# A change to a kernel

A Trainium2 kernel in raw Bass. Each change is traced through the code before it is run; then its result is given, and at the end why.

## The inputs

From the reference program:

~~~python
D_MODEL = 1024
BATCH = 1
SEQ = 1024
DEPTH = 2
POOL_WIDTH = 512
POOL_WINDOWS = (2, 4, 8, 16)
POOL_GROUP = POOL_WIDTH // len(POOL_WINDOWS)
CONV_WIDTH = 512
CONV_K = 3
AB_IN = 2 * POOL_WIDTH + 4 * CONV_WIDTH
AB_MIX = POOL_WIDTH + CONV_WIDTH
MLA_HEADS = 16
QK_NOPE = 64
QK_ROPE = 32
V_HEAD = 64
Q_LORA = 768
KV_LORA = 256
QK_HEAD = QK_NOPE + QK_ROPE
MLA_WIDTH = MLA_HEADS * V_HEAD
C_IN = Q_LORA + KV_LORA + QK_ROPE + MLA_WIDTH
ROPE_THETA = 10000.0
Q_BLOCK = 128
EPS = 1e-6
N_EVEN = (DEPTH + 1) // 2
N_ODD = DEPTH // 2
kernel_name = "hybrid_pool_shortconv_mla_trunk"
_drawn_inputs = setup_inputs
def setup_inputs(seed: int = 0) -> dict:
    key = jax.random.key(seed)
    ks = jax.random.split(key, 17)
    nrm = jax.random.normal
    f32 = jnp.float32
    x = nrm(ks[0], (BATCH, SEQ, D_MODEL), f32)
    offset = jax.random.randint(ks[1], (BATCH, 1), 0, 1024, dtype=jnp.int32)
    positions = (offset + jnp.arange(SEQ, dtype=jnp.int32)[None, :]).astype(jnp.int32)
    return {
        "x": x,
        "positions": positions,
        "norm_ab": 1.0 + 0.02 * nrm(ks[2], (N_EVEN, D_MODEL), f32),
        "w_in_ab": nrm(ks[3], (N_EVEN, D_MODEL, AB_IN), f32) * D_MODEL ** -0.5,
        "pool_w": nrm(ks[4], (N_EVEN, len(POOL_WINDOWS), POOL_GROUP, POOL_GROUP), f32) * POOL_GROUP ** -0.5,
        "pool_scale": 1.0 + 0.1 * nrm(ks[5], (N_EVEN, POOL_WIDTH), f32),
        "conv_w": nrm(ks[6], (N_EVEN, CONV_K, CONV_WIDTH), f32) * CONV_K ** -0.5,
        "w_out_ab": nrm(ks[7], (N_EVEN, AB_MIX, D_MODEL), f32) * AB_MIX ** -0.5,
        "norm_c": 1.0 + 0.02 * nrm(ks[8], (N_ODD, D_MODEL), f32),
        "w_in_c": nrm(ks[9], (N_ODD, D_MODEL, C_IN), f32) * D_MODEL ** -0.5,
        "q_lat_norm": 1.0 + 0.02 * nrm(ks[10], (N_ODD, Q_LORA), f32),
        "w_uq": nrm(ks[11], (N_ODD, Q_LORA, MLA_HEADS * QK_HEAD), f32) * Q_LORA ** -0.5,
        "kv_lat_norm": 1.0 + 0.02 * nrm(ks[12], (N_ODD, KV_LORA), f32),
        "w_ukv": nrm(ks[13], (N_ODD, KV_LORA, MLA_HEADS * (QK_NOPE + V_HEAD)), f32) * KV_LORA ** -0.5,
        "q_head_norm": 1.0 + 0.02 * nrm(ks[14], (N_ODD, QK_HEAD), f32),
        "k_head_norm": 1.0 + 0.02 * nrm(ks[15], (N_ODD, QK_HEAD), f32),
        "w_out_c": nrm(ks[16], (N_ODD, MLA_WIDTH, D_MODEL), f32) * MLA_WIDTH ** -0.5,
    }
def setup_inputs(seed=0):
    import zlib
    import numpy as np
    out = dict(_drawn_inputs(seed))
    spreads = {}
    factors = {'norm_ab': 3.122,
     'norm_c': 8.0,
     'q_lat_norm': 8.0,
     'kv_lat_norm': 8.0,
     'q_head_norm': 8.0,
     'k_head_norm': 8.0}
    for name, (base, spread) in spreads.items():
        noise = np.random.default_rng([zlib.crc32(name.encode()), seed]).standard_normal(out[name].shape)
        drawn = base * np.exp(spread * noise) if base else spread * noise
        out[name] = __import__('jax').numpy.asarray(drawn.astype(out[name].dtype))
    for name, factor in factors.items():
        out[name] = (out[name] * factor).astype(out[name].dtype)
    return out
~~~

## The kernel

This version passes the check below. Parts that the changes do not touch are left out, as marked.

~~~python
from contextlib import ExitStack
import concourse.bass as bass
import numpy as np
from concourse import mybir
F32 = mybir.dt.float32
F32R = mybir.dt.float32r
I32 = mybir.dt.int32
ACT = mybir.ActivationFunctionType
ALU = mybir.AluOpType
AX_X = mybir.AxisListType.X
P = 128
BANK = 512
S = 1024
D = 1024
NT = S // P
NK = D // P
# ... lines 17 to 21 left out
HEADS, NOPE, ROPE, VH = 16, 64, 32, 64
QKH = NOPE + ROPE
HALF = ROPE // 2
Q_LORA, KV_LORA = 768, 256
KQ, KKV = Q_LORA // P, KV_LORA // P
Q_COLS = HEADS * QKH
KV_COLS = HEADS * (NOPE + VH)
# ... lines 29 to 32 left out
SCALE = float(QKH) ** -0.5
MASKED = -1e30
PAIRS = HEADS // 2
# ... lines 36 to 41 stand in the diff
    def __call__(self, ins):
        self.n += 1
# ... lines 44 to 52 left out
def three_passes(nc, out, w_hi, w_lo, a_hi, a_lo, first, last):
    nc.tensor.matmul(out, w_hi, a_hi, start=first, stop=False)
    nc.tensor.matmul(out, w_hi, a_lo, start=False, stop=False)
    return nc.tensor.matmul(out, w_lo, a_hi, start=False, stop=last)
def phase(nc, name):
    ctx = ExitStack()
    def sb(n, shape, dt=F32):
        return ctx.enter_context(nc.sbuf_tensor(f"{name}_{n}", shape, dt))
    def ps(n, shape):
        return ctx.enter_context(nc.psum_tensor(f"{name}_{n}", shape, F32))
    def sem(n):
        return ctx.enter_context(nc.semaphore(f"{name}_{n}"))
    return ctx, sb, ps, sem
def constants(nc, ident, mask):
    ctx, sb, ps, sem = phase(nc, "const")
# ... lines 68 to 83 left out
def mixers(nc, x, gamma, w_in, pool_w, pool_scale, conv_w, ident, act_hi, act_lo, y, w_out, w_next, w_next_in):
    ctx, sb, ps, sem = phase(nc, "mix")
    with ctx:
        w = sb("w", [P, 2, NK, P])
        w_hi = sb("w_hi", [P, 2, NK, P], F32R)
        w_lo = sb("w_lo", [P, 2, NK, P], F32R)
# ... lines 90 to 111 left out
        proj = ps("proj", [P, 2, S])
# ... lines 113 to 118 left out
        turned, act_high, act_done = sem("turned"), sem("act_high"), sem("act_done")
        small = [sem(f"small{n}") for n in range(3)]
        hi_done, lo_done, proj_ready, evacuated = sem("hi_done"), sem("lo_done"), sem("proj_ready"), sem("evacuated")
# ... lines 122 to 124 left out
        dest = [u, za, hb, bb, cb, zb]
        w_rows = w_in.rearrange("(k p) n -> p k n", p=P)
        with nc.Block() as block:
            @block.sync
            def _(sp):
# ... lines 130 to 134 left out
                def load(m, j, col):
                    sp.wait_ge(lo_done, m + 1)
                    sp.dma_start(w[:, j % 2], w_rows[:, :, col]).then_inc(w_loaded[j % 2], 16)
                for j in range(2, 6):
                    load(j, j, slice(j * MIX, j * MIX + P))
                for k in range(NK):
                    sp.dma_start(w_next[:, k, :], w_out[k * P:(k + 1) * P, :]).then_inc(w_next_in[k], 16)
                with sp.Fori(1, GROUPS) as g:
                    for j in range(6):
                        load(6 * g + j, j, bass.ds(sp.snap(g * P + j * MIX), P))
            @block.gpsimd
# ... lines 146 to 151 stand in the diff
                def square(t):
                    act.wait_ge(x_in[t], 16)
                    if t:
                        act.wait_ge(squared, t)
                    nc.scalar.activation(squares[:], x_sb[:, t, :], ACT.Square,
                                         accum_out=ss[:, t:t + 1]).then_inc(squared, 1)
                def act_tile(t):
                    act.wait_ge(turned, t + 1)
                    nc.scalar.activation(act_hi[:, :, t * P:(t + 1) * P], tp[:, t % 2], ACT.Copy).then_inc(act_high, 1)
# ... lines 161 to 166 left out
                def high(m):
                    act.wait_ge(w_loaded[m % 2], 16 * (m // 2 + 1))
                    act.wait_ge(proj_ready, m + 1)
# ... lines 170 to 184 stand in the diff
                    if 1 <= m < N - 1:
                        high(m + 1)
# ... lines 187 to 189 left out
                    nc.scalar.activation(dest[m % 6][:], proj[:, m % 2], ACT.Silu if m % 6 in (1, 5) else ACT.Copy
                                         ).then_inc(evacuated, 1)
                    if m % 6 == 0:
                        nc.scalar.activation(pw_hi[:], pw[:, m // 6], ACT.Copy).then_inc(pw_high, 1)
            @block.vector
            def _(dve):
                link = Chain(dve, chain)
                def low(m):
                    dve.wait_ge(hi_done, m + 1)
                    nc.vector.tensor_tensor(w_lo[:, m % 2], w[:, m % 2], f32(w_hi[:, m % 2]),
                                            ALU.subtract).then_inc(lo_done, 1)
# ... lines 201 to 208 stand in the diff
                def norm(t):
                    nc.vector.scalar_tensor_tensor(xn[:, t % 2], x_sb[:, t, :], rstd[:, t:t + 1], gam[:],
                                                   ALU.mult, ALU.mult).then_inc(normed, 1)
                def act_low(t):
                    dve.wait_ge(act_high, t + 1)
# ... lines 214 to 232 stand in the diff
                def pool_sums(g):
                    win = WINDOWS[g]
                    src, n = u, 0
                    step = 1
                    while step < win:
                        dst = sums[:, n % 2]
                        link(nc.vector.tensor_tensor(dst[:, step:], src[:, step:], src[:, :S - step], ALU.add))
                        link(nc.vector.tensor_copy(dst[:, :step], src[:, :step]))
                        src, n, step = dst, n + 1, 2 * step
# ... lines 242 to 249 left out
                    nc.vector.tensor_tensor(d_lo[:], other, f32(d_hi[:]), ALU.subtract).then_inc(d_ready, 1)
# ... lines 251 to 279 left out
                def transpose(t):
                    pe.wait_ge(normed, t + 1)
                    pe.wait_ge(act_done, t + 1)
                    for k in range(NK):
                        last = nc.tensor.transpose(tp[:, t % 2, k], xn[:, t % 2, k * P:(k + 1) * P], ident[:])
                    last.then_inc(turned, 1)
# ... lines 286 to 324 left out
class Weights:
    def __init__(self, nc, keep, name):
        self.nc = nc
        self.w = keep.enter_context(nc.sbuf_tensor(f"{name}_w", [P, 2, NK, P], F32))
        self.w_hi = keep.enter_context(nc.sbuf_tensor(f"{name}_w_hi", [P, 2, NK, P], F32R))
        self.w_lo = keep.enter_context(nc.sbuf_tensor(f"{name}_w_lo", [P, 2, NK, P], F32R))
        self.w_loaded = [keep.enter_context(nc.semaphore(f"{name}_w_loaded{n}")) for n in range(2)]
        self.hi_done = keep.enter_context(nc.semaphore(f"{name}_hi_done"))
        self.lo_done = keep.enter_context(nc.semaphore(f"{name}_lo_done"))
    def load(self, sp, w_in, m, slot, col):
        sp.wait_ge(self.lo_done, m + 1)
        sp.dma_start(self.w[:, slot], w_in.rearrange("(k p) n -> p k n", p=P)[:, :, col]).then_inc(
            self.w_loaded[slot], 16)
    def high(self, act, m, proj_ready=None):
# ... lines 339 to 341 left out
        self.nc.scalar.activation(self.w_hi[:, m % 2], self.w[:, m % 2], ACT.Copy).then_inc(self.hi_done, 1)
    def low(self, dve, m):
        dve.wait_ge(self.hi_done, m + 1)
        self.nc.vector.tensor_tensor(self.w_lo[:, m % 2], self.w[:, m % 2], f32(self.w_hi[:, m % 2]),
                                     ALU.subtract).then_inc(self.lo_done, 1)
def output_projection(nc, name, features, res_dram, dest, w, w_hi, w_lo, w_in, norm=None, following=None):
    ctx, sb, ps, sem = phase(nc, name)
    with ctx:
        a_hi = sb("a_hi", [P, 2, NK, P], F32R)
# ... lines 351 to 357 stand in the diff
        stored = [sem(f"stored{n}") for n in range(SLOTS)]
        if norm:
            gamma, ident, act_hi, act_lo = norm
            gam = sb("gamma", [P, D])
# ... lines 362 to 370 left out
            turned, act_high, act_done = sem("turned"), sem("act_high"), sem("act_done")
        with nc.Block() as block:
            @block.sync
            def _(sp):
                def load(t):
                    n = t % SLOTS
                    sp.dma_start(res[:, n, :], res_dram[t * P:(t + 1) * P, :]).then_inc(res_in[n], 16)
# ... lines 378 to 395 left out
            def _(act):
                if norm:
                    act.dma_start(gam[:], gamma.to_broadcast([P, D])).then_inc(gamma_in, 16)
                def split_features(t):
                    act.wait_ge(projected, t + 1)
                    nc.scalar.activation(a_hi[:, t % 2], features[:, :, t * P:(t + 1) * P],
                                         ACT.Copy).then_inc(a_high, 1)
                split_features(0)
# ... lines 404 to 418 stand in the diff
                        following[1].high(act, t - 2)
            @block.vector
            def _(dve):
                dve.sem_inc(added, 2)
                if following:
                    dve.sem_inc(following[1].lo_done, 2)
                def low_features(t):
                    dve.wait_ge(a_high, t + 1)
                    nc.vector.tensor_tensor(a_lo[:, t % 2], features[:, :, t * P:(t + 1) * P],
                                            f32(a_hi[:, t % 2]), ALU.subtract).then_inc(a_done, 1)
                low_features(0)
                for k in range(NK):
# ... lines 431 to 443 stand in the diff
                    if norm:
                        one = slice(t, t + 1)
                        dve.wait_ge(squared, t + 1)
                        link(nc.vector.tensor_scalar(ms[:, one], ss[:, one], 1.0 / D, EPS, ALU.mult, ALU.add))
# ... lines 448 to 453 stand in the diff
                                                ALU.subtract).then_inc(act_done, 1)
                    if following and t in (2, 3):
                        following[1].low(dve, t - 2)
            @block.tensor
            def _(pe):
                def transpose(t):
                    pe.wait_ge(normed, t + 1)
                    if t:
                        pe.wait_ge(act_done, t)
                    for k in range(NK):
                        last = nc.tensor.transpose(tp[:, k], xn[:, k * P:(k + 1) * P], ident[:])
                    last.then_inc(turned, 1)
                pe.sem_inc(projected, 2)
                for t in range(NT):
                    pe.wait_ge(a_done, t + 1)
                    pe.wait_ge(added, t + 1)
                    for k in range(NK):
                        if t == 0:
                            pe.wait_ge(w_done, k + 1)
                        if norm and t and k == NK - 2:
                            transpose(t - 1)
                        for c in range(2):
                            cols = slice(c * BANK, (c + 1) * BANK)
# ... lines 477 to 486 stand in the diff
        gam = sb("gam", [P, KQ + KKV])
        squares = sb("squares", [P, S])
        sq = sb("sq", [P, 2, S])
        krt = sb("krt", [P, S])
# ... lines 491 to 501 left out
        kr = sb("kr", [P, NT, ROPE])
# ... lines 503 to 509 stand in the diff
        small_in = [sem(f"small_in{n}") for n in range(3)]
        proj_ready, evacuated = sem("proj_ready"), sem("evacuated")
# ... lines 512 to 514 left out
        LAT = KQ + KKV
        N = LAT + 1 + NK
        with nc.Block() as block:
            @block.sync
            def _(sp):
# ... lines 520 to 522 left out
                for k in range(KKV):
                    sp.dma_start(w_next[:, k, :], w_ukv[k * P:(k + 1) * P, :]).then_inc(w_next_in[k], 16)
# ... lines 525 to 529 left out
            def _(pool):
# ... lines 531 to 534 left out
                for n, m in enumerate([1, 2, 3, 4, 5, 7]):
                    if n:
                        pool.wait_ge(summed, n)
                    pool.wait_ge(squared, m + 1)
                    total = sq[:, 0 if m < KQ else 1, :]
# ... lines 540 to 552 stand in the diff
                act.wait_ge(gam_in[1], 16)
                for m in range(N):
                    if 1 <= m < N - 1:
                        weights.high(act, m + 1, proj_ready)
                    act.wait_ge(proj_ready, m + 3)
                    src = proj[:, m % 2]
                    if m < LAT:
# ... lines 560 to 567 left out
                        nc.scalar.activation(sq_dst, src, ACT.Square).then_inc(squared, 1)
# ... lines 569 to 575 left out
            def _(dve):
# ... lines 577 to 617 left out
                link(nc.vector.tensor_tensor(k_rope[:, :, :HALF], prod[:, 0], prod[:, 1], ALU.subtract))
                link(nc.vector.tensor_tensor(k_rope[:, :, HALF:], prod[:, 2], prod[:, 3], ALU.add))
                for m in range(LAT + 6, N):
# ... lines 621 to 637 stand in the diff
                    tile(LAT + j, j % 2)
                pe.wait_ge(ones_set, 1)
                pe.wait_ge(summed, LAT - 2)
# ... lines 641 to 655 left out
def _two_pi_parts():
# ... lines 657 to 659 left out
        parts.append(float(np.floor(rest / unit) * unit))
        rest -= parts[-1]
# ... lines 662 to 668 stand in the diff
        STEPS = 2 * NT
        def shared(name, like, blocks, dt):
            return nc.alloc_sbuf_tensor_at(name, [P, blocks, Q_COLS], dt, offset=like)
        at = -(-nc.sbuf_base // 32) * 32
# ... lines 673 to 678 left out
        RING = 4
# ... lines 680 to 701 left out
        projected, squared, v_done = sem("projected"), sem("squared"), sem("v_done")
# ... lines 703 to 708 stand in the diff
        half = KV_COLS // 2
# ... lines 710 to 730 left out
        def rms(n):
            return rms_qkv[:, 1 if n < NT else 0, n % NT:n % NT + 1]
        with nc.Block() as block:
            @block.sync
# ... lines 735 to 756 stand in the diff
                    if n >= 2:
# ... lines 758 to 766 stand in the diff
                    act.wait_ge(w_kv_in[k], 16)
                    for c in range(2):
                        cols = slice(c * half, (c + 1) * half)
                        nc.scalar.activation(w_kv_hi[:, k, cols], w_kv[:, k, cols], ACT.Copy).then_inc(kv_high, 1)
                for n in range(STEPS):
                    if n + 1 < STEPS:
                        split_features(n + 1)
                    if n == NT:
                        for k in range(EARLY, KQ):
                            act.wait_ge(uq_in[k], 16)
                            nc.scalar.activation(late_hi[:, k - EARLY, :], late[:, k - EARLY, :],
                                                 ACT.Copy).then_inc(uq_high, 1)
                    act.wait_ge(projected, n + 3)
# ... lines 780 to 785 left out
                    if n < NT:
                        if n >= 2:
                            act.wait_ge(v_stored[n % 2], 16 * (n // 2))
                        kv = out[:, n % 2].rearrange("p b c -> p (b c)").rearrange("p (h d) -> p h d", h=HEADS)
                        nc.scalar.activation(v[:, n % 2], kv[:, :, NOPE:], ACT.Copy, scale=rms(n)).then_inc(v_done, 1)
                        if n >= RING:
                            act.wait_ge(x_stored[n % RING], 16 * (n // RING))
                        nc.scalar.activation(x[:, n % RING, :, :NOPE], kv[:, :, :NOPE], ACT.Copy,
                                             scale=rms(n)).then_inc(k_done, 1)
# ... lines 795 to 800 stand in the diff
                def low_features(n):
                    dve.wait_ge(a_high, n + 1)
                    src, ks = features(n)
                    nc.vector.tensor_tensor(a_lo[:, n % 2, ks], src, f32(a_hi[:, n % 2, ks]),
                                            ALU.subtract).then_inc(a_done, 1)
                low_features(0)
                for k in range(KKV):
                    for c in range(2):
                        cols = slice(c * half, (c + 1) * half)
                        dve.wait_ge(kv_high, 2 * k + c + 1)
                        nc.vector.tensor_tensor(w_kv_lo[:, k, cols], w_kv[:, k, cols], f32(w_kv_hi[:, k, cols]),
                                                ALU.subtract).then_inc(kv_done, 1)
# ... lines 813 to 882 left out
            def _(pe):
# ... lines 884 to 906 left out
                with pe.Fori(NT // 2, NT) as i:
                    for e in range(2):
                        pe.wait_ge(k_done, NT + 1 + e)
                        pe.wait_ge(scaled, 2 * i + e - 1)
# ... lines 911 to 922 stand in the diff
        neg_max = sb("neg_max", [P, 2, NT])
        total = sb("total", [P, 2, NT])
        inv = sb("inv", [P, 2, NT])
        probs = [[sb(f"probs{c}{e}", [P, 4, (c + 1) * BANK]) for e in range(2)] for c in range(2)]
        pt_hi = sb("pt_hi", [P, 3, BANK], F32R)
        pt_lo = sb("pt_lo", [P, 3, BANK], F32R)
        o_part = sb("o_part", [P, BANK])
        carrier = sb("carrier", [P, 4])
        o_sum = sb("o_sum", [P, 2, BANK])
# ... lines 932 to 938 stand in the diff
        t_high = sem("t_high")
# ... lines 940 to 950 left out
        def is_head(h, n):
            return isinstance(h, int) and h == n
# ... lines 953 to 958 left out
        def slot(h, p):
# ... lines 960 to 971 left out
        def walk(w, Fori):
# ... lines 973 to 1001 left out
            def scores_0(h, e, pair, new_head=True):
# ... lines 1003 to 1006 left out
                w.product(h, e, 0, 0)
                w.turn(h, e, 0, 3)
# ... lines 1009 to 1017 stand in the diff
                    w.gating(h - 1, 1 - e, 1, pair)
# ... lines 1019 to 1055 left out
        class Idle:
# ... lines 1057 to 1059 left out
            def tile(self, h, e, p): pass
            def finish_tiles(self): pass
            def turn(self, h, e, c, j): pass
            def product(self, h, e, c, j): pass
            def output(self, h, e, c): pass
            def gating(self, h, e, c, pair): pass
        def block_cols(c, j):
            return slice(max(0, j - 4 * c) * P, BANK)
        with nc.Block() as block:
            @block.sync
            def _(sp):
# ... lines 1071 to 1083 stand in the diff
                    first = [sp.snap(pair * 2 * width) for _, _, width in parts]
                    sp.wait_ge(s_ready, 20 * pair - 14)
                    load(0, first[0])
                    load(1, first[1])
# ... lines 1088 to 1090 left out
            def _(pool):
# ... lines 1092 to 1098 left out
                    def tile(self, h, e, p):
                        if not is_head(h, 0):
                            pool.wait_ge(gated, 2 * h + (-1, -1, -1, 0, 0, 0, 1, 1)[p])
                        if p >= 2:
                            self.normalise(h, e, p - 2)
                        elif p == 0 and not is_head(h, 0):
                            self.normalise(h - 1, 1 - e, 6)
                            self.normalise(h - 1, 1 - e, 7)
# ... lines 1107 to 1124 left out
                pool.sem_inc(gated, 2)
                walk(Pool(), pool.Fori)
            @block.scalar
            def _(act):
                class Act(Idle):
                    def turn_part(self, n, which, sl, at, e):
                        for c in range(2):
# ... lines 1132 to 1136 left out
                            nc.scalar.activation(t_hi[e][which][0:QKH, cols], s_ps[0:QKH, sl, cols], ACT.Copy,
                                                 scale=1.0 if which else gqk[0:QKH, 1:2]).then_inc(t_high, 1)
                    def turn_q(self, h, e):
                        self.turn_part(2 * h, 0, slot_q(h), ring_q(h), e)
# ... lines 1141 to 1147 stand in the diff
                    def exponentials(self, h, e, p):
                        act.wait_ge(s_free, ring(h, p) + 3)
# ... lines 1150 to 1153 left out
                    def tile(self, h, e, p):
                        if p:
                            self.exponentials(h, e, p - 1)
                        elif not is_head(h, 0):
                            self.exponentials(h - 1, 1 - e, 7)
# ... lines 1159 to 1171 left out
            def _(dve):
                class Dve(Idle):
# ... lines 1174 to 1188 left out
                    def inverse(self, h, e, p, at=None):
# ... lines 1190 to 1192 left out
                        i = TILES[p]
                        nc.vector.reciprocal(inv[:, e, i:i + 1], total[:, e, i:i + 1]).then_inc(inv_done, 1)
                    def tile(self, h, e, p):
                        at = ring(h, p)
                        if p >= 2:
                            self.inverse(h, e, p - 2, at)
                        elif p == 0 and not is_head(h, 0):
                            self.inverse(h - 1, 1 - e, 6, at)
                        else:
                            dve.wait_ge(s_ready, at + 1)
                            nc.vector.memset(carrier[:, 2 * e + p:2 * e + p + 1], 0.0)
                        i = TILES[p]
                        n = (i + 1) * P
                        nc.vector.tensor_tensor_reduce(probs[i // 4][e][:, i % 4, :n], scores(h, p, 0, n),
                                                       mask[:, S - n:], -SCALE, 3e38, ALU.add, ALU.min,
                                                       neg_max[:, e, i:i + 1]).then_inc(s_free, 1)
                        if p == 0 and not is_head(h, 0):
                            self.inverse(h - 1, 1 - e, 7)
# ... lines 1211 to 1213 left out
                    def turn(self, h, e, c, j):
                        n, cols = 4 * c + j, block_cols(c, j)
                        dve.wait_ge(pt_high, 12 * h + n + 1)
                        nc.vector.tensor_tensor(pt_lo[:, n % 3, cols], pt_ps[:, n % 3, cols],
                                                f32(pt_hi[:, n % 3, cols]), ALU.subtract).then_inc(pt_low, 1)
# ... lines 1219 to 1223 left out
                dve.sem_inc(s_free, 2)
                dve.sem_inc(pt_low, 3)
                dve.sem_inc(o_summed, 1)
                walk(Dve(), dve.Fori)
            @block.tensor
# ... lines 1229 to 1235 stand in the diff
                                                       stage[:, t, e * QKH:(e + 1) * QKH], ident[:])
                            if t == NT // 2 - 1:
# ... lines 1238 to 1243 left out
                    def tile(self, h, e, p):
                        if p == 0:
                            pe.wait_ge(s_free, ring_k(h) + 3)
                        pe.wait_ge(s_free, ring(h, p) + (-1 if alone(h, p) else 1))
                        q_hi, q_lo = t_hi[e][0], t_lo[e][0]
                        k_hi, k_lo = t_hi[e][1], t_lo[e][1]
                        i = TILES[p]
                        qs = slice(i * P, (i + 1) * P)
                        for kc in range(i // 4 + 1):
                            ks = slice(kc * BANK, min((kc + 1) * BANK, (i + 1) * P))
                            last = three_passes(nc, scores(h, p, ks.start, ks.stop), q_hi[0:QKH, qs], q_lo[0:QKH, qs],
                                                k_hi[0:QKH, ks], k_lo[0:QKH, ks], True, True)
                        last.then_inc(s_ready, 1)
# ... lines 1257 to 1265 left out
                    def product(self, h, e, c, j):
                        n, cols = 4 * c + j, block_cols(c, j)
                        pe.wait_ge(pt_low, 12 * h + n + 4)
                        if j == 0:
                            pe.wait_ge(v_low, h + 1)
                            pe.wait_ge(o_summed, 2 * h + c + 1)
                        nc.tensor.matmul(o_ps[:, cols], v2[e][:, j, :], pt_hi[:, n % 3, cols],
                                         start=(j == 0), stop=False)
                        nc.tensor.matmul(o_ps[:, cols], v2[e][:, j, :], pt_lo[:, n % 3, cols], start=False,
                                         stop=(j == 4 * c + 3)).then_inc(pv_done, 1)
                walk(Pe(), pe.Fori)
def a_pair(h, e):
    return (h - e + 2) // 2
def hybrid_trunk(nc, x, positions, norm_ab, w_in_ab, pool_w, pool_scale, conv_w, w_out_ab, norm_c, w_in_c,
                 q_lat_norm, w_uq, kv_lat_norm, w_ukv, q_head_norm, k_head_norm, w_out_c, out):
    x1_d = nc.dram_tensor("x1_scratch", [S, D], F32, kind="Internal").ap()
    q_d = nc.dram_tensor("q_scratch", [S, Q_COLS], F32, kind="Internal").ap()
    k_d = nc.dram_tensor("k_scratch", [S, Q_COLS], F32, kind="Internal").ap()
    v_d = nc.dram_tensor("v_scratch", [S, HEADS * VH], F32, kind="Internal").ap()
    with ExitStack() as keep:
        def sb(n, shape, dt=F32, ctx=keep):
            return ctx.enter_context(nc.sbuf_tensor(n, shape, dt))
        ident = sb("ident", [P, P])
        mask = sb("mask", [P, S])
        gqk = sb("gqk", [P, 2])
        rms_qkv = sb("rms_qkv", [P, 2, NT])
        k_rope_ss = sb("k_rope_ss", [P, NT])
        k_rope = sb("k_rope", [P, NT, ROPE])
        q_tab = sb("q_tab", [P, 4, NT, HALF])
        BIG = NK * S * 4
        base = -(-nc.sbuf_base // 32) * 32
        sb("arena01", [P, 2, NK, S])
        w_out0_in = [keep.enter_context(nc.semaphore(f"w_out0_in{k}")) for k in range(NK)]
# ... lines 1299 to 1305 stand in the diff
            sb("arena23", [P, 2, NK, S], F32, layers)
            w_out0, w_out0_lo = big(0, "w_out0"), big(0, "w_out0_lo", F32R)
            features, act1_lo = big(2, "features"), big(2, "act1_lo", F32R)
            act1_hi = big(3, "act1_hi", F32R)
# ... lines 1310 to 1317 stand in the diff
            w_kv = nc.alloc_sbuf_tensor_at("w_kv", [P, KKV, KV_COLS], F32, offset=w_kv_at)
# ... lines 1319 to 1329 stand in the diff
          "w_in_c", "q_lat_norm", "w_uq", "kv_lat_norm", "w_ukv", "q_head_norm", "k_head_norm", "w_out_c"]
# ... lines 1331 to 1343 left out
~~~

## The check

Each version is built for the chip and then run in the instruction-level simulator with its race detector on. The run must end, and the outputs must be finite and agree with the reference within bounds. A version can fail by a data race, a semaphore race, a deadlock, NaN or inf, wrong values, a read of memory that it has not written, or a refusal by the build. The simulator fills memory that was never written with NaN and refuses most reads of bytes that still belong to an earlier tile.

## Change 1, to the kernel above

~~~diff
--- before.py
+++ after.py
@@ -36,6 +36,8 @@
 TILES = (0, 1, 2, 3, 7, 6, 5, 4)
 def f32(ap):
     return ap.bitcast(F32)
+def by_tile(dram):
+    return dram.rearrange("(t p) c -> p t c", p=P)
 class Chain:
     def __init__(self, eng, sem, base=0):
         self.eng, self.sem, self.base, self.n = eng, sem, base, 0
@@ -146,6 +148,9 @@
             def _(pool):
                 nc.gpsimd.iota(count[:], pattern=[[1, max(WINDOWS)]], base=1, channel_multiplier=0,
                                allow_small_or_imprecise_dtypes=True).then_inc(counted, 1)
+                for m in range(2):
+                    pool.wait_ge(hi_done, m + 1)
+                    nc.gpsimd.tensor_tensor(w_lo[:, m], w[:, m], f32(w_hi[:, m]), ALU.subtract).then_inc(lo_done, 1)
             @block.scalar
             def _(act):
                 act.dma_start(gam[:], gamma.to_broadcast([P, D])).then_inc(gamma_in, 16)
@@ -170,15 +175,13 @@
                     nc.scalar.activation(w_hi[:, m % 2], w[:, m % 2], ACT.Copy).then_inc(hi_done, 1)
                 act.sem_inc(evacuated, 2)
                 high(0)
+                act_tile(0)
                 high(1)
-                square(4)
-                act_tile(0)
-                square(5)
-                act_tile(1)
-                square(6)
-                act_tile(2)
+                for t in range(1, 4):
+                    act_tile(t)
+                    square(t + 3)
                 square(7)
-                for t in range(3, NT):
+                for t in range(4, NT):
                     act_tile(t)
                 act.wait_ge(small[0], 16)
                 for m in range(N):
@@ -201,8 +204,8 @@
                 dve.sem_inc(lo_done, 2)
                 dve.sem_inc(mixed, 1)
                 dve.sem_inc(act_done, 2)
-                def statistics(half):
-                    ts = slice(half * NT // 2, (half + 1) * NT // 2)
+                def statistics(first, end):
+                    ts = slice(first, end)
                     dve.wait_ge(squared, ts.stop)
                     link(nc.vector.tensor_scalar(ms[:, ts], ss[:, ts], 1.0 / D, EPS, ALU.mult, ALU.add))
                     rsqrt(nc, link, rstd[:, ts], tmp[:, ts], ms[:, ts])
@@ -214,19 +217,20 @@
                     cols = slice(t * P, (t + 1) * P)
                     nc.vector.tensor_tensor(act_lo[:, :, cols], tp[:, t % 2], f32(act_hi[:, :, cols]),
                                             ALU.subtract).then_inc(act_done, 1)
-                statistics(0)
+                statistics(0, 2)
                 dve.wait_ge(gamma_in, 16)
                 norm(0)
                 norm(1)
-                low(0)
+                statistics(2, 4)
                 for t in range(NT):
-                    if t == 1:
-                        low(1)
                     act_low(t)
-                    if t == 2:
-                        statistics(1)
-                    if t + 2 < NT:
-                        norm(t + 2)
+                    if t == 3:
+                        statistics(4, NT)
+                        norm(4)
+                    if t >= 3 or t < 2:
+                        nxt = t + 2
+                        if nxt < NT:
+                            norm(nxt)
                 dve.wait_ge(counted, 1)
                 dve.wait_ge(small[1], 16)
                 dve.wait_ge(small[2], 16)
@@ -351,7 +355,7 @@
         a_lo = sb("a_lo", [P, 2, NK, P], F32R)
         SLOTS = 3
         res = sb("res", [P, SLOTS, D])
-        out = ps("out", [P, 2, D])
+        out = following[2] if following else ps("out", [P, 2, D])
         res_in = [sem(f"res_in{n}") for n in range(SLOTS)]
         w_high, w_done, a_high, a_done = sem("w_high"), sem("w_done"), sem("a_high"), sem("a_done")
         projected, added = sem("projected"), sem("added")
@@ -404,15 +408,17 @@
                 for k in range(NK):
                     act.wait_ge(w_in[k], 16)
                     nc.scalar.activation(w_hi[:, k, :], w[:, k, :], ACT.Copy).then_inc(w_high, 1)
+                split_features(1)
                 for t in range(NT):
-                    if t + 1 < NT:
-                        split_features(t + 1)
                     if norm:
                         act.wait_ge(added, t + 3)
                         if t:
                             act.wait_ge(squared, t)
                         nc.scalar.activation(squares[:], res[:, t % SLOTS, :], ACT.Square,
                                              accum_out=ss[:, t:t + 1]).then_inc(squared, 1)
+                    if t + 2 < NT:
+                        split_features(t + 2)
+                    if norm:
                         act.wait_ge(turned, t + 1)
                         nc.scalar.activation(act_hi[:, :, t * P:(t + 1) * P], tp[:], ACT.Copy).then_inc(act_high, 1)
                     if following and t in (2, 3):
@@ -431,13 +437,12 @@
                     dve.wait_ge(w_high, k + 1)
                     nc.vector.tensor_tensor(w_lo[:, k, :], w[:, k, :], f32(w_hi[:, k, :]),
                                             ALU.subtract).then_inc(w_done, 1)
+                low_features(1)
                 if norm:
                     link = Chain(dve, scalars)
                     dve.wait_ge(gamma_in, 16)
                 for t in range(NT):
                     n = t % SLOTS
-                    if t + 1 < NT:
-                        low_features(t + 1)
                     dve.wait_ge(res_in[n], 16 * (t // SLOTS + 1))
                     dve.wait_ge(projected, t + 3)
                     nc.vector.tensor_tensor(res[:, n, :], out[:, t % 2, :], res[:, n, :], ALU.add).then_inc(added, 1)
@@ -448,6 +453,9 @@
                         rsqrt(nc, link, rstd[:, one], tmp[:, one], ms[:, one])
                         nc.vector.scalar_tensor_tensor(xn[:], res[:, n, :], rstd[:, one], gam[:],
                                                        ALU.mult, ALU.mult).then_inc(normed, 1)
+                    if t + 2 < NT:
+                        low_features(t + 2)
+                    if norm:
                         dve.wait_ge(act_high, t + 1)
                         cols = slice(t * P, (t + 1) * P)
                         nc.vector.tensor_tensor(act_lo[:, :, cols], tp[:], f32(act_hi[:, :, cols]),
@@ -477,10 +485,19 @@
                             last = three_passes(nc, out[:, t % 2, cols], a_hi[:, t % 2, k], a_lo[:, t % 2, k],
                                                 w_hi[:, k, cols], w_lo[:, k, cols], k == 0, k == NK - 1)
                     last.then_inc(projected, 1)
-                if norm:
-                    transpose(NT - 1)
+                if following:
+                    early, ps_next = following[1], following[2]
+                    pe.wait_ge(act_done, NT // 2)
+                    for m in range(2):
+                        pe.wait_ge(early.lo_done, m + 3)
+                        pe.wait_ge(added, NT + 1 + m)
+                        for k in range(NK):
+                            if m and k == 3:
+                                transpose(NT - 1)
+                            three_passes(nc, ps_next[:, m, :BANK], early.w_hi[:, m, k], early.w_lo[:, m, k],
+                                         act_hi[:, k, :BANK], act_lo[:, k, :BANK], k == 0, k == NK - 1)
 def latent_projection(nc, w_in, positions, q_lat_g, kv_lat_g, q_head_g, k_head_g, ident, act_hi, act_lo,
-                      latent, gate, rms_qkv, q_tab, k_rope, k_rope_ss, weights, w_ukv, w_next, w_next_in):
+                      latent, gate, rms_qkv, q_tab, k_rope, k_rope_ss, weights, proj, w_ukv, w_next, w_next_in):
     ctx, sb, ps, sem = phase(nc, "lat")
     with ctx:
         w_hi, w_lo, lo_done = weights.w_hi, weights.w_lo, weights.lo_done
@@ -503,7 +520,6 @@
         ktab = sb("ktab", [P, 4, NT, HALF])
         prod = sb("prod", [P, 4, NT, HALF])
         kr2 = sb("kr2", [P, NT, ROPE])
-        proj = ps("proj", [P, 2, S])
         small_ps = ps("small", [P, BANK])
         turned_ps = ps("turned", [P, NT, ROPE])
         gam_in = [sem("gam_in0"), sem("gam_in1")]
@@ -540,13 +556,13 @@
                     nc.gpsimd.tensor_tensor(total, total, squares[:], ALU.add).then_inc(summed, 1)
             @block.scalar
             def _(act):
+                act.sem_inc(evacuated, 2)
                 with nc.allow_non_contiguous_dma(reason="a few scalars per channel or token"):
                     act.dma_start(gam[:, :KQ], q_lat_g.rearrange("(k p) -> p k", p=P)).then_inc(gam_in[0], 16)
                     act.dma_start(gam[:, KQ:], kv_lat_g.rearrange("(k p) -> p k", p=P)).then_inc(gam_in[1], 16)
                     act.dma_start(pos_i[:], positions.rearrange("(t p) -> p t", p=P)).then_inc(small_in[0], 16)
                 act.dma_start(head_g[:, 0], q_head_g[:, NOPE:].to_broadcast([P, ROPE])).then_inc(small_in[1], 16)
                 act.dma_start(head_g[:, 1], k_head_g[:, NOPE:].to_broadcast([P, ROPE])).then_inc(small_in[2], 16)
-                act.sem_inc(evacuated, 2)
                 act.wait_ge(reduced, 2)
                 nc.scalar.activation(trig[:], red[:], ACT.Sin).then_inc(trig_done, 1)
                 act.wait_ge(gam_in[0], 16)
@@ -621,17 +637,19 @@
                     weights.low(dve, m)
             @block.tensor
             def _(pe):
-                def tile(m, slot):
+                def tile(m, slot, chunks=range(2)):
                     pe.wait_ge(lo_done, m + 3)
                     pe.wait_ge(evacuated, m + 1)
-                    for c in range(2):
+                    for c in chunks:
                         for k in range(NK):
                             cols = slice(c * BANK, (c + 1) * BANK)
                             last = three_passes(nc, proj[:, slot, cols], w_hi[:, slot, k], w_lo[:, slot, k],
                                                 act_hi[:, k, cols], act_lo[:, k, cols], k == 0, k == NK - 1)
                     last.then_inc(proj_ready, 1)
                 pe.sem_inc(proj_ready, 2)
-                with pe.Fori(0, LAT // 2) as i:
+                for m in range(2):
+                    tile(m, m, (1,))
+                with pe.Fori(1, LAT // 2) as i:
                     for e in range(2):
                         tile(2 * i + e, e)
                 for j in range(3):
@@ -662,7 +680,7 @@
     return parts + [float(np.float32(rest))]
 TWO_PI = _two_pi_parts()
 def head_projections(nc, w_kv, w_kv_lo, w_kv_at, w_kv_in, w_uq, latent, rms_qkv, q_tab, k_rope, k_rope_ss,
-                     q_head_g, k_head_g, gqk, q_d, k_d, v_d, q_stored):
+                     q_head_g, k_head_g, gqk, q_d, k_d, v_d, q_stored, stages, loaded):
     ctx, sb, ps, sem = phase(nc, "heads")
     with ctx:
         EARLY = KQ - 2
@@ -703,6 +721,7 @@
         k_done = sem("k_done")
         chain, reduced, scaled = sem("chain"), sem("reduced"), sem("scaled")
         turned, multiplied, half_read = sem("turned"), sem("multiplied"), sem("half_read")
+        q_first, q_copied = sem("q_first"), sem("q_copied")
         x_stored = [sem(f"x_stored{e}") for e in range(RING)]
         g_in, g_made = [sem("g_in0"), sem("g_in1")], sem("g_made")
         v_stored = [sem(f"v_stored{e}") for e in range(2)]
@@ -735,22 +754,32 @@
             def _(sp):
                 for k in range(EARLY):
                     sp.dma_start(uq[:, k, :], w_uq[k * P:(k + 1) * P, :]).then_inc(uq_in[k], 16)
+                with nc.allow_non_contiguous_dma(reason="a few scalars per channel"):
+                    sp.dma_start(gqk[0:QKH, 0:1], q_head_g.rearrange("a d -> d a")).then_inc(g_in[0], 16)
+                    sp.dma_start(gqk[0:QKH, 1:2], k_head_g.rearrange("a d -> d a")).then_inc(g_in[1], 16)
                 for n in range(STEPS):
                     t, e = n % NT, n % 2
+                    if n == STEPS - 1:
+                        for slot in range(RING):
+                            sp.wait_ge(x_stored[slot], 16 * len(range(slot, STEPS - 1, RING)))
+                        for slot in range(2):
+                            sp.wait_ge(v_stored[slot], 16 * (NT // 2))
+                        sp.wait_ge(projected, STEPS + 2)
+                        k_st, q_st, v_st = (stages[name] for name in "kqv")
+                        sp.dma_start(k_st[:], by_tile(k_d)[:, :, :2 * QKH]).then_inc(loaded["k"], 16)
+                        sp.dma_start(q_st[:, :NT - 1], by_tile(q_d)[:, :NT - 1, :2 * QKH]).then_inc(q_first, 16)
+                        sp.dma_start(v_st[:], by_tile(v_d)[:, :, :2 * VH]).then_inc(loaded["v"], 16)
                     sp.wait_ge(turned, n + 1 + (n == STEPS - 1))
                     dest, flat = k_d if n < NT else q_d, x[:, n % RING].rearrange("p h d -> p (h d)")
                     if n == STEPS - 1:
-                        for part, done in ((slice(0, 2 * QKH), q_stored[0]), (slice(2 * QKH, Q_COLS), q_stored[1])):
-                            sp.dma_start(dest[t * P:(t + 1) * P, part], flat[:, part]).then_inc(done, 16)
+                        sp.dma_start(dest[t * P:(t + 1) * P, :], flat).then_inc(q_stored, 16)
                         continue
                     sp.dma_start(dest[t * P:(t + 1) * P, :], flat).then_inc(x_stored[n % RING], 16)
                     if n < NT:
                         sp.dma_start(v_d[t * P:(t + 1) * P, :],
                                      v[:, e].rearrange("p h d -> p (h d)")).then_inc(v_stored[e], 16)
-                for e in range(RING):
-                    sp.wait_ge(x_stored[e], 16 * len(range(e, STEPS - 1, RING)))
-                for e in range(2):
-                    sp.wait_ge(v_stored[e], 16 * (NT // 2))
+                sp.wait_ge(q_first, 16)
+                sp.sem_inc(loaded["q"], 16)
             @block.scalar
             def _(act):
                 def split_features(n):
@@ -758,9 +787,6 @@
                         act.wait_ge(projected, n + 1)
                     src, ks = features(n)
                     nc.scalar.activation(a_hi[:, n % 2, ks], src, ACT.Copy).then_inc(a_high, 1)
-                with nc.allow_non_contiguous_dma(reason="a few scalars per channel"):
-                    act.dma_start(gqk[0:QKH, 0:1], q_head_g.rearrange("a d -> d a")).then_inc(g_in[0], 16)
-                    act.dma_start(gqk[0:QKH, 1:2], k_head_g.rearrange("a d -> d a")).then_inc(g_in[1], 16)
                 act.sem_inc(k_done, 2)
                 split_features(0)
                 for k in range(KKV):
@@ -795,6 +821,10 @@
                     if 1 <= n <= EARLY:
                         act.wait_ge(uq_in[n - 1], 16)
                         nc.scalar.activation(uq_hi[:, n - 1, :], uq[:, n - 1, :], ACT.Copy).then_inc(uq_high, 1)
+                act.wait_ge(turned, STEPS + 1)
+                nc.scalar.activation(stages["q"][:, NT - 1], x[:, (STEPS - 1) % RING, :2].rearrange("p h d -> p (h d)"),
+                                     ACT.Copy).then_inc(q_copied, 1)
+                act.wait_ge(q_copied, 1)
             @block.vector
             def _(dve):
                 link = Chain(dve, chain)
@@ -911,12 +941,11 @@
                         step(2 * i + e, e, KQ, 3, uq_ready,
                              lambda k, cc: uq_hi[:, k, cc] if k < EARLY else late_hi[:, k - EARLY, cc],
                              lambda k, cc: uq_lo[:, k, cc] if k < EARLY else late_lo[:, k - EARLY, cc])
-def attention(nc, q_d, k_d, v_d, q_stored, gqk, ident, mask, gate, w_out, w_next, w_next_in):
+def attention(nc, q_d, k_d, v_d, q_stored, gqk, stages, loaded, ident, mask, gate, w_out, w_next, w_next_in):
     ctx, sb, ps, sem = phase(nc, "att")
     with ctx:
-        q_st = sb("q_st", [P, NT, 2 * QKH])
-        k_st = sb("k_st", [P, NT, 2 * QKH])
-        v_st = sb("v_st", [P, NT, 2 * VH])
+        sb("stages_place", [P, NT, 2 * (QKH + QKH + VH)])
+        q_st, k_st, v_st = (stages[name] for name in "qkv")
         t_hi = [[sb(f"{n}t_hi{e}", [P, S], F32R) for n in "qk"] for e in range(2)]
         t_lo = [[sb(f"{n}t_lo{e}", [P, S], F32R) for n in "qk"] for e in range(2)]
         v2 = [sb(f"v2{e}", [P, NT, 2 * VH], F32R) for e in range(2)]
@@ -932,7 +961,6 @@
         s_ps = ps("s_ps", [P, 2, S])
         pt_ps = ps("pt_ps", [P, 3, BANK])
         o_ps = ps("o_ps", [P, BANK])
-        loaded = [sem(f"loaded_{n}") for n in "qkv"]
         s_ready = sem("s_ready")
         s_free = sem("s_free")
         half_ready = sem("half_ready")
@@ -1009,9 +1037,9 @@
                 w.product(h, e, 0, 1)
                 w.tile(h + 1, 1 - e, 1)
                 w.product(h, e, 0, 2)
-                w.product(h, e, 0, 3)
                 if new_head:
                     w.turn_k(h + 2, e)
+                w.product(h, e, 0, 3)
                 w.output(h, e, 0)
                 w.tile(h + 1, 1 - e, 2)
                 if not is_head(h, 0):
@@ -1071,13 +1099,9 @@
                 parts = ((q_st, q_d, QKH), (k_st, k_d, QKH), (v_st, v_d, VH))
                 def load(n, first):
                     dst, src, width = parts[n]
-                    view = src.rearrange("(t p) c -> p t c", p=P)
-                    sp.dma_start(dst[:], view[:, :, bass.ds(first, 2 * width)]).then_inc(loaded[n], 16)
-                load(1, 0)
-                sp.wait_ge(q_stored[0], 16)
-                load(0, 0)
-                load(2, 0)
-                sp.wait_ge(q_stored[1], 16)
+                    view = by_tile(src)
+                    sp.dma_start(dst[:], view[:, :, bass.ds(first, 2 * width)]).then_inc(loaded["qkv"[n]], 16)
+                sp.wait_ge(q_stored, 16)
                 for k in range(NK):
                     sp.dma_start(w_next[:, k, :], w_out[k * P:(k + 1) * P, :]).then_inc(w_next_in[k], 16)
                 with sp.Fori(1, PAIRS) as pair:
@@ -1141,7 +1165,7 @@
                     def turn_k(self, h, e):
                         self.turn_part(2 * h + 1, 1, 1, ring_k(h), e)
                     def split_v(self, h, e):
-                        act.wait_ge(loaded[2], a_pair(h, e) * 16)
+                        act.wait_ge(loaded["v"], a_pair(h, e) * 16)
                         if not (is_head(h, 0) or is_head(h, 1)):
                             act.wait_ge(pv_done, 12 * h - 12)
                         nc.scalar.activation(v2[e][:, :, rows(e)], v_st[:, :, rows(e)], ACT.Copy).then_inc(v_high, 1)
@@ -1229,7 +1253,7 @@
             def _(pe):
                 class Pe(Idle):
                     def transposes(self, n, stage, at, sl, h, e):
-                        pe.wait_ge(loaded[n], a_pair(h, e) * 16)
+                        pe.wait_ge(loaded["qk"[n]], a_pair(h, e) * 16)
                         pe.wait_ge(s_free, at + 1)
                         for t in range(NT):
                             last = nc.tensor.transpose(s_ps[0:QKH, sl, t * P:(t + 1) * P],
@@ -1299,7 +1323,8 @@
         w_out1_in = [keep.enter_context(nc.semaphore(f"w_out1_in{k}")) for k in range(NK)]
         def big(n, name, dt=F32):
             return nc.alloc_sbuf_tensor_at(name, [P, NK, S], dt, offset=base + n * BIG)
-        q_stored = [keep.enter_context(nc.semaphore(f"q_stored{n}")) for n in range(2)]
+        q_stored = keep.enter_context(nc.semaphore("q_stored"))
+        loaded = {name: keep.enter_context(nc.semaphore(f"loaded_{name}")) for name in "qkv"}
         w_kv_in = [keep.enter_context(nc.semaphore(f"w_kv_in{k}")) for k in range(KKV)]
         constants(nc, ident, mask)
         with ExitStack() as layers:
@@ -1310,8 +1335,9 @@
             mixers(nc, x[0], norm_ab, w_in_ab[0], pool_w[0], pool_scale[0], conv_w[0], ident,
                    big(1, "act0_hi", F32R), big(3, "act0_lo", F32R), features, w_out_ab[0], w_out0, w_out0_in)
             lat_weights = Weights(nc, layers, "lat")
+            lat_ps = layers.enter_context(nc.psum_tensor("lat_proj", [P, 2, S], F32))
             output_projection(nc, "out0", features, x[0], x1_d, w_out0, big(1, "w_out0_hi", F32R), w_out0_lo,
-                              w_out0_in, (norm_c, ident, act1_hi, act1_lo), (w_in_c[0], lat_weights))
+                              w_out0_in, (norm_c, ident, act1_hi, act1_lo), (w_in_c[0], lat_weights, lat_ps))
             latent, gate = big(1, "latent"), big(0, "gate")
             w_kv_at = -(-nc.sbuf_base // 32) * 32
             sb("kv_place_early", [P, KKV, KV_COLS], F32, layers)
@@ -1319,11 +1345,14 @@
             w_kv_lo = nc.alloc_sbuf_tensor_at("w_kv_lo", [P, KKV, KV_COLS], F32R, offset=w_kv_at)
             latent_projection(nc, w_in_c[0], positions[0], q_lat_norm[0], kv_lat_norm[0], q_head_norm,
                               k_head_norm, ident, act1_hi, act1_lo, latent, gate, rms_qkv, q_tab, k_rope,
-                              k_rope_ss, lat_weights, w_ukv[0], w_kv, w_kv_in)
+                              k_rope_ss, lat_weights, lat_ps, w_ukv[0], w_kv, w_kv_in)
+        st_at = -(-nc.sbuf_base // 32) * 32
+        stages = {name: nc.alloc_sbuf_tensor_at(f"{name}_st", [P, NT, 2 * w], F32, offset=st_at + n * NT * 2 * QKH * 4)
+                  for n, (name, w) in enumerate((("q", QKH), ("k", QKH), ("v", VH)))}
         head_projections(nc, w_kv, w_kv_lo, w_kv_at, w_kv_in, w_uq[0], latent, rms_qkv, q_tab, k_rope, k_rope_ss,
-                         q_head_norm, k_head_norm, gqk, q_d, k_d, v_d, q_stored)
+                         q_head_norm, k_head_norm, gqk, q_d, k_d, v_d, q_stored, stages, loaded)
         w_out1 = big(1, "w_out1")
-        attention(nc, q_d, k_d, v_d, q_stored, gqk, ident, mask, gate, w_out_c[0], w_out1, w_out1_in)
+        attention(nc, q_d, k_d, v_d, q_stored, gqk, stages, loaded, ident, mask, gate, w_out_c[0], w_out1, w_out1_in)
         with nc.sbuf_tensor("w_out1_hi", [P, NK, D], F32R) as w_hi:
             output_projection(nc, "out1", gate, x1_d, out[0], w_out1, w_hi, big(1, "w_out1_lo", F32R), w_out1_in)
 INPUTS = ["x", "positions", "norm_ab", "w_in_ab", "pool_w", "pool_scale", "conv_w", "w_out_ab", "norm_c",
~~~

### Trace

1. The hunks in order.
- `by_tile`: a DRAM view helper.
- Mixers, Pool: writes `w_lo[:, 0]` and `w_lo[:, 1]`, increments `lo_done`.
- Mixers, Act: reorders `high(1)`, `square(4..7)` and `act_tile`.
- Mixers, DVE: `statistics` takes a range, `low(0)` and `low(1)` go, `norm` is reordered.
- Output projection: `out` may be `following[2]`; feature splits run two tiles ahead; PE adds early products for w_in_c.
- Latent: `proj` comes from outside; m = 0, 1 do only chunk 1.
- Heads: `gqk` loads move to SP; `stages`, `loaded`, `q_first`, `q_copied` are new; `q_stored` becomes one semaphore.
- Attention: stages are passed in; `turn_k` moves before the last product of chunk 0.
- Trunk: `lat_ps`, `stages`, `loaded` are allocated.

2. Mixers norms. `statistics(0, 2)` waits `squared` 2, then norm(0), norm(1), then `statistics(2, 4)`. The loop gives t=0: norm(2); t=1: norm(3); t=2: none; t=3: `statistics(4, NT)`, norm(4), norm(5); t=4: norm(6); t=5: norm(7). Each tile is normed once. Does norm(4) overwrite `xn[:, 0]` too early? Its reader is transpose(2), and `act_low(2)` waited on `act_high`, which followed `turned` 3. Closed.

3. Can `squared` 8 deadlock? Act issues act_tile(1), square(4), act_tile(2), square(5), act_tile(3), square(6), square(7), all before act_tile(4). act_tile(3) needs only norm(3), issued at t=1. There is no cycle.

4. Mixers `lo_done`. The increments are now `dve.sem_inc(lo_done, 2)`, two from Pool, and DVE's `low(m)` from m=2. Pool waits `hi_done` m+1 before reading `w` and `w_hi`, so its inputs are ordered. For `load(2)`, `lo_done >= 3` needs DVE's 2 and Pool's first, since Pool alone reaches 2.

5. Can value 4 be reached without Pool's m=1? `low(2)` on DVE waits `hi_done` 3. That comes from `high(2)`, which waits `w_loaded[0]` 32 and `proj_ready` 3. The load needs `lo_done` 3, which is Pool m=0. The offset m+1, with w_hi slot 0 freed by tile 0, implies `proj_ready` starts at 2, so 3 means tile 0 finished. Act reaches `high(2)` at the head of iteration m=1, before waiting for tile 1. No printed wait in that chain demands Pool's m=1 instruction to be complete. Pool has only waited for `hi_done` 2; it may still be running.

6. Then 2 + 1 (Pool m=0) + 1 (`low(2)`) = 4 can meet `load(3)`'s `sp.wait_ge(lo_done, 4)`, and SP would overwrite `w[:, 1]` while Pool subtracts from it. Previously `low(0)`, `low(1)`, `low(2)` were all on one strict FIFO engine, so the count named the tile; the move drops that order. The mixers' PE tile order is left out: if it takes tile 1's operands before finishing tile 0, the chain would be ordered. In simulated time Pool's m=1 is probably long finished, but order is judged by waits.

7. Is the Pool operation legal? Operands are all SBUF, with fp32 inputs and an F32R output; GpSimd is barred from PSUM. The Trainium skill does not say whether Pool may write F32R.

8. Output projection, out0. t=0: Act waits `added` 3, squares, then `split_features(2)` waits `projected` 3. DVE adds, norms, runs `low_features(2)`, then waits `act_high` 1. PE tile 1 needs `a_done` 2, supplied by `low_features(1)` ahead of the loop, and transposes tile 0 inside it. At t=5 the last split is tile 7. For out1, without norm, splits wait only on `projected`. No cycle.

9. Early products. `act_done` 4 covers tokens 0..511. `early.lo_done` reaches 3 and 4 at t=2, 3. m=0 writes a bank of out slot 0, last read by add 6: `added` 2+7 = 9 = NT+1. m=1 needs 10, add 7. Transpose(7) sits at m=1, k=3, in separate `tp` banks, so `turned` 8 arrives. The removed final transpose is replaced.

10. Latent. Tiles 0 and 1 do bank 1 of each slot; bank 0 came from out0 on the same PE, whose matmuls complete in program order. Each accumulation has its own bank, so `first_mm`, which the Trainium skill's PSUM page gives whole-bank scope, clears nothing foreign. `Fori(1, 4)` covers m=2..7. PSUM is 4 + 1 + 1 banks.

11. Stages take 8·512·4 = 16384 bytes and alias the start of heads' space. SP waits `projected` 18 = 2+16, so every weight read by PE is over; which heads tensors lie there is in omitted lines. Stores 0..14 are counted: 4, 4, 4, 3 per ring slot; v has 4 per slot. q tiles 0..6 come by DMA, and Act copies tile 7 after `turned` 17. The q, k and v offsets 0, 6144, 12288 do not overlap.

12. At the phase end the final q store may still read x slot 3; only SP waits `q_stored` in attention. The earlier `q_stored[1]` part was likewise outstanding for bytes 768 onward, but the first 768 bytes did gate q's load. Whether attention memory overlaps them depends on omitted allocations; it stays a lesser doubt.

13. Attention `turn_k` moves ahead of a product identically in every engine's walk. The product needs `pt_low` from `turn(0, 3)`, already earlier; k's load depends on `s_ready`, which products do not increment. No new cycle shows.

14. The first fault met is `lo_done` in the mixers: two engines increment it with no printed order between Pool's second and DVE's `low(2)`, and waits at 4 can be met by either. A race detector would likely call it a semaphore race. The hidden PE order leaves room for a pass.

Verdict before the run: it fails with a semaphore race (chance of passing: 42 in 100).

### Result

The version failed with a data race.

~~~text
RaceCondition: Single-core race (core 0)
WRITE(att_probs10) without proper synchronization with prior op READ(heads_x) that updates q_stored to 16, but this WRITE only waited on q_stored >= 0. The prior op is SDMA packets on HWDGE queue of SP (qSPDynamicHW) engines 0,1,2,3,4,5,6,7,8,9,10,11,12,13,14,15 (#107 on engine 0).
Prior Instruction I-3273 :  SP DMACopy wait:S[heads_turned]>=17 out=[dt.float32@q_scratch_set+1376256:[[1536, 128], [1, 1536]]] in=[dt.float32@heads_x_set+4608:[[6144, 128], [1, 1536]]] queue=qSPDynamicHW mode=Copy oob_is_err=True cce_op=AluOpType.bypass single_packet=False ant_dge_precooked=True  update:S[q_stored]+=16
Current Instruction I-5103 : DVE TENSOR_TENSOR_REDUCE_ADD_MIN out=[dt.float32@att_probs10_set+2048:[[4096, 128], [1, 896]], dt.float32@att_neg_max_set+6:[[16, 128], [1, 1]]] in=[dt.float32@att_s_ps_set+1024:[[2048, 128], [1, 896]], dt.float32@mask_set+128:[[1024, 128], [1, 896]], 300000000000000000000000000000000000000, -0.10206207261596575] isa_opcode=174 verify=True op_name=TENSOR_TENSOR_REDUCE_ADD_MIN rd1_en=True subdim=0 shape=CustomDveShape.TTSS imm2=0.0 row=1 perf_max=0 stateful=False 
~~~

## Trying a fix

Step 12 found it: the final q store, now one DMA with `q_stored`, still reads `heads_x` at 4608, slot 3, while DVE writes `att_probs10`. Formerly q and v loads queued behind it in the same rings; now they precede it. DVE must wait for `q_stored` 16 before its walk.

~~~diff
--- before.py
+++ after.py
@@ -1249,4 +1249,5 @@
                 dve.sem_inc(pt_low, 3)
                 dve.sem_inc(o_summed, 1)
+                dve.wait_ge(q_stored, 16)
                 walk(Dve(), dve.Fori)
             @block.tensor
~~~

DVE's tile write is the first into this part of `att_probs10`, and Act's exponentials follow through `s_free`. The silent p = 4 write suggests that slot 3 lies wholly inside that tensor. No cycle arises: the store was issued in the heads phase, and the initial increments precede the wait. The early loads and the first transposes still overlap the store. A later fault that this one hid, in attention or out1, is the main risk. Chance of passing: 83 in 100.

The patched version passed the check.

The run confirms that `dve.wait_ge(q_stored, 16)` removes the race and that the check finds no other fault behind it; the patched version was not run on a chip. It cures the fault but orders more than needed: all of DVE's walk waits, so its first tiles lose their overlap with the final store. A wait in `Dve.tile` at head 0, p == 4, would cover `probs[1][0]`. That slot 3 lies inside `att_probs10` rests on left-out allocations.

## Why change 1 failed

The deciding rule comes from the DMA queues. A later packet's write in one ring comes after an earlier packet's read, and nothing is ordered across engines. The Trainium skill's DMA page adds that only the full increment shows that a DMA has finished.

Before the change `load(1, 0)` and `load(0, 0)` were both issued behind the final store's two parts, and PE's waits for them passed the ring order on to DVE. On a chip a late store would send attention data to q_scratch. Whether it is ever late is not run.

The trace in hindsight. Step 12 reached the place and dropped it: "it stays a lesser doubt". It also excused it because the earlier `q_stored[1]` part "was likewise outstanding". That holds at the phase end, but the comparison overlooked `load(0, 0)`, which PE awaited before any score. The step had already written that only SP waits `q_stored`; it did not go on to ask whether DVE's chain carries that wait.

Step 11 checked the copy that feeds q, not the order which the moved loads had given.

Step 14 ranked `lo_done` first, on the reading in steps 5 and 6. The patched version keeps those Pool lines and passes, so they are no fault to this check. Step 14 took the absence of a printed wait for likely evidence of a race, although step 6 had admitted that the PE order was unseen; the chip question stays open there.

To carry over. When a load that followed a store is replaced by an on-chip copy or an earlier load, list every engine that later reuses the store's source bytes and check that each is still ordered after the store's read, for example by a wait for its full semaphore count, directly or through a chain, or by a wait for the full count of a later load in the same rings.
